# A change to a kernel

A Trainium2 kernel in raw Bass. Each change is traced through the code before it is run; then its result is given, and at the end why.

## The inputs

From the reference program:

~~~python
D_MODEL = 1024
BATCH = 1
SEQ = 512
DEPTH = 1
CHUNK = 64
Q_BLOCK = 128
ROPE_THETA = 500000.0
EPS = 1e-6
NEG = -1e30
MLA_HEADS = 8
MLA_Q_LORA = 384
MLA_KV_LORA = 256
MLA_NOPE = 64
MLA_ROPE = 32
MLA_V = 64
DSA_HEADS = 8
DSA_HEAD_DIM = 64
DSA_ROT = DSA_HEAD_DIM // 4
IDX_HEADS = 8
IDX_DIM = 64
IDX_ROT = IDX_DIM // 4
DSA_TOPK_MAX = 256
N_GROUPS = 8
EXPERTS_PER_GROUP = 4
N_EXPERTS = N_GROUPS * EXPERTS_PER_GROUP
EXPERT_FF = 256
TOPK_IN_GROUP = 2
IN_SIZES = (
    MLA_Q_LORA,
    MLA_KV_LORA,
    MLA_ROPE,
    DSA_HEADS * DSA_HEAD_DIM,
    DSA_HEADS * DSA_HEAD_DIM,
    DSA_HEADS * DSA_HEAD_DIM,
    IDX_HEADS * IDX_DIM,
    IDX_DIM,
    IDX_HEADS,
    D_MODEL,
    D_MODEL,
)
IN_WIDTH = sum(IN_SIZES)
DEPTH_2 = 2
HEAD_DIM = 128
ROT_DIM = HEAD_DIM // 4
DIL_PAIRS = ((128, 1), (512, 4), (2048, 16))
N_GROUPS_2 = len(DIL_PAIRS)
A_HEADS = D_MODEL // HEAD_DIM
A_WIDTH = A_HEADS * HEAD_DIM
A_QKV = N_GROUPS_2 * A_WIDTH
B_KEY = 128
B_VAL = 128
def setup_inputs(seed=0):
    out = dict(first_inputs(seed))
    for name, value in second_inputs(seed + 1).items():
        if name != "x":
            out[name + "_2"] = value
    return out
def setup_inputs(seed=0):
    import zlib
    import numpy as np
    out = dict(_drawn_inputs(seed))
    spreads = {}
    factors = {'mla_q_norm_g': 3.529,
     'mla_kv_norm_g': 2.89,
     'b_router_group': 4.009,
     'b_router_expert': 4.466,
     'q_gain_a_2': 8.0,
     'k_gain_a_2': 8.0,
     'mem_norm_gain_2': 8.0,
     'mem_q_gain_2': 8.0,
     'mem_k_gain_2': 8.0,
     'o_gain_b_2': 8.0}
    for name, (base, spread) in spreads.items():
        noise = np.random.default_rng([zlib.crc32(name.encode()), seed]).standard_normal(out[name].shape)
        drawn = base * np.exp(spread * noise) if base else spread * noise
        out[name] = __import__('jax').numpy.asarray(drawn.astype(out[name].dtype))
    for name, factor in factors.items():
        out[name] = (out[name] * factor).astype(out[name].dtype)
    return out
~~~

## The kernel

This version passes the check below. Parts that the changes do not touch are left out, as marked.

~~~python
from contextlib import ExitStack
import numpy as np
import concourse.bass as bass
from concourse import mybir
F32 = mybir.dt.float32
F32R = mybir.dt.float32r
I32 = mybir.dt.int32
ALU = mybir.AluOpType
ACT = mybir.ActivationFunctionType
AX = mybir.AxisListType
P = 128
T, D = 512, 1024
NT, KD = T // P, D // P
# ... lines 14 to 26 left out
MH = 4
# ... lines 28 to 30 left out
def shape_constants():
    parts, at, n = [], {}, 0
    def add(name, a):
        nonlocal n
        a = np.ascontiguousarray(a, np.float32).reshape(P, -1)
        at[name] = (n, a.shape[1])
# ... lines 37 to 76 left out
    return np.concatenate(parts, 1), at, (base_end, moe_end, dil_end, n)
CONST, CAT, (C_BASE, C_MOE, C_DIL, C_ALL) = shape_constants()
def build(nc, A, out):
    ctx = ExitStack()
    with ctx:
# ... lines 82 to 84 left out
        def S(name):
            if name not in sems:
                sems[name] = ctx.enter_context(nc.semaphore(name))
            return sems[name]
# ... lines 89 to 99 left out
        ACC = [pb[:, i, :] for i in range(4)]
# ... lines 101 to 146 left out
        CH = {}
        def chunk(name, srcs, n, at, k, per, nt=NT, mem=False, order=None):
# ... lines 149 to 158 left out
            chunks.append(dict(first=first, count=k // per, n=n, at=at, per=per, nt=nt, mem=mem))
# ... lines 160 to 204 left out
        def gate_chunks(l, w, c0, w_out):
            for i in THIRDS[l] if l == 0 else ():
                chunk(f"gate{l}{i}", [w[:, :, c0 + 512 * i:c0 + 512 * i + 512]], 512, 0, 8, 2)
            for i in range(2):
                chunk(f"fin{l}{i}", [tiled(w_out)[:, :, 512 * i:512 * i + 512]], 512, 8, 12, 2,
                      order=[4 * i + k for i in THIRDS[l] for k in range(4)])
        THIRDS = ((0, 2, 1), (2, 0, 1))
# ... lines 212 to 220 left out
        GATES = THIRDS[1][:1], THIRDS[1][1:]
        memory_chunks(1, w_b[:, :, 3072:3584])
        for hh in range(2):
# ... lines 224 to 226 left out
            for i in GATES[hh]:
                chunk(f"gate1{i}", [w_b[:, :, 3584 + 512 * i:4096 + 512 * i]], 512, 0, 8, 2)
# ... lines 229 to 242 left out
        def raw_slot(p):
            if p in HELD:
                return held[HELD.index(p)][:, 0:slot_cols(p)]
            return wraw[:, ring_at(p) % RAW, 0:slot_cols(p)]
        def raw_loaded(p):
            if p in HELD:
                return raw_held[HELD.index(p)], 96
# ... lines 250 to 274 left out
        for hh in range(2):
# ... lines 276 to 293 left out
        acc_free = [S(f"acc_free{t}") for t in range(NT)]
# ... lines 295 to 349 left out
        rs_perm = stat(4)
# ... lines 351 to 359 left out
        def mla_unit(i):
            h, qt = i // NT, i % NT
            kw = P * (qt + 1)
            return dict(q=qaT[0:96, h, qt * P:qt * P + P], k=kaT[0:96, h, 0:kw], mask=cmask[:, 512 - kw:512], scale=96 ** -0.5,
                        kw=kw, v=[v_a[:, b, 64 * h:64 * h + 64] for b in range(qt + 1)],
                        dv=64, o=o_tok[:, qt, 64 * h:64 * h + 64], sb=att_s_sb, pt=att_pt)
        def dsa_unit(i):
# ... lines 367 to 370 left out
            return dict(q=qkbT[r0:r0 + 64, h // 2, qt * P:qt * P + P], k=qkbT[r0:r0 + 64, 4 + h // 2, 0:kw], mask=mask, scale=0.125,
# ... lines 372 to 375 left out
        before, iota_g, iota_s, empty, tok1, mod4, by4 = (const(k, c_moe, C_BASE) for k in ("before", "iota_g", "iota_s", "empty", "tok1",
                                                                                            "mod4", "by4"))
# ... lines 378 to 431 left out
        mix = take(6144, NT, 1536)
# ... lines 433 to 436 left out
        held = [view(at + 1024 * i, 1024) for at, n in ((mem_at + 2304, 2), (gen_at, 2), (big_at + 2048, 2)) for i in range(n)]
# ... lines 438 to 476 left out
        res2 = view(l2_0 + (C_DIL - C_MOE) + 896, 4096, NT, D)
        gla_at = n_arena - (C_ALL - C_DIL) - 160
        top[0] = gla_at
        c_gla = take(C_ALL - C_DIL)
        lmask, seg = (const(k, c_gla, C_DIL) for k in ("lmask", "seg"))
        lmask = lmask.rearrange("p (l c) -> p l c", c=P)
        og = take(P)
        lbl = take(16, 2, 8)
        lb = take(8)
        lb1 = take(8)
        top[0] = l2_0
        at_ltok = top[0]
        l_tok = take(2048, NT, 512)
        lA = l_tok.rearrange("p a b -> p (a b)").rearrange("p (s t) -> p s t", s=NT)
        at_lq = top[0]
        lq = take(2048, 4, T)
        lk = take(2048, 4, T)
        lf = take(2048, 4, T)
        lv = take(2048, NT, 512)
        G64 = take(2048, 4, T)
# ... lines 497 to 503 stand in the diff
        far = [small[:, far_at + 16 * i:far_at + 16 * i + 16].rearrange("p (h b) -> p h b", h=4) for i in range(4)]
        lA_at = top[0]
        assert lA_at + 2048 <= gla_at
        lAs = [view(lA_at, 2048, NT, T), lA]
        diags = [view(at, 2560, NT, 640)[:, :, 0:P] for at in (lA_at, at_ltok)]
        def halves(a, half):
            v = a.rearrange("p (n s c) -> p n s c", s=2, c=half)
            return v[:, :, 0, :], v[:, :, 1, :]
        def AT_perm(a, k):
            return a[:, k, :].rearrange("p (r t q) -> p t q r", r=4, t=NT)
        def dil_unit(hd, r):
            b = hd % 2
            q = lambda g: qT[:, b, g, r * P:r * P + P]
            sc = lambda g: q_rs[b][:, r, g:g + 1]
            return dict(s=[(DS[0], q(0), kT[:, b, 0, :], wmask[:, (3 - r) * P:(7 - r) * P], sc(0)),
                           (DS[1], q(1), kT[:, b, 1, r * P:r * P + P], dmask[:, 0:P], sc(1)),
                           (DS[2], q(2), kT[:, b, 2, r * P:r * P + P], dmask[:, P:2 * P], sc(2))],
                        v=[v2[:, b, c, 0:P] for c in range(4)] + [v2[:, b, r, P:2 * P], v2[:, b, r, 2 * P:3 * P]],
                        o=mix[:, r, P * hd:P * hd + P], U=AU["dil"] + NT * hd + r)
        DS = [SC[0], SC[1][:, 0:P], SC[1][:, P:2 * P]]
        D_OUT = SC[1][:, 2 * P:3 * P]
        def attention_step(i):
            return ("scores", "probs", "output")[i % 3], i // 3
        AHEAD = 3
# ... lines 528 to 535 stand in the diff
        BESIDE_DSA = tiles_of("gb0", "gb1")
        left = tiles_of("qkvb0", "qkvb1")[8:]
        BESIDE_MLA = [left[3 * (i // NT) + i % NT - 1] if i % NT else None for i in range(8 * NT)]
        def halving(m):
            return 9 * (m // 10) + max(m % 10, 1) - 1
        def mem_pair(l, i):
            h, q = i // 2, 2 * (i % 2)
            return dict(q=[qmT[:, h, P * t:P * t + P] for t in (q, q + 1)], k=kmT[:, h, :],
                        scale=ns[f"qm{l}"]["rs"].rearrange("p (q h) -> p h q", h=MH)[:, h, q:q + 2],
                        v=[vm[l][:, b, P * h:P * h + P] for b in range(2)],
                        o=[mix[:, t, 1024 + P * h:1152 + P * h] for t in (q, q + 1)], sb=ms_sb[i % 2], pt=mpt[i % 2])
        pair = lambda a: [a[:, MEM * u:MEM * u + MEM] for u in range(2)]
        pair_mx = [att_mx[:, 2 * i:2 * i + 2] for i in range(2)]
        pair_rl = [att_mx[:, 4 + 2 * i:6 + 2 * i] for i in range(3)]
        pair_nm = [att_nm[:, 2 * i:2 * i + 2] for i in range(2)]
        pair_l = [att_l[:, 2 * i:2 * i + 2] for i in range(2)]
        NEXT = ("qd0", "fl0")
        BESIDE_MEM = [[tiles_of(nm)[8 + i - i // 4] if i % 4 < 3 else None for i in range(8)] for nm in NEXT]
        block = ctx.enter_context(nc.Block())
        NORMS = (("n1", 4, 0, 0), ("cq", 4, 0, 0), ("ckv", 4, 0, 0), ("mem0", 2, 2, 0), ("ffn", 8, 0, 0),
                 ("n2", 8, 0, 0), ("km0", 0, 8, 2), ("qm0", 0, 0, 4), ("mem1", 2, 2, 0), ("n3", 4, 4, 0), ("km1", 0, 8, 2),
# ... lines 557 to 560 left out
        def so_far(name, what, n):
            return sum(row[what] for row in NORMS[:ORDER.index(name)]) + n
# ... lines 563 to 585 left out
        def wait_acc(eng, j, t):
            c = chunks[j]
            if t == c["nt"] - 1:
                eng.wait_ge(piece_used, c["first"] + c["count"])
            else:
                eng.wait_ge(acc_ready, readies[j] + t + 1)
# ... lines 592 to 598 left out
        def wait_read(eng, name, t):
            eng.wait_ge(acc_free[t], bank_uses[CH[name]][t] + 1)
# ... lines 601 to 607 left out
        def _(pool):
# ... lines 609 to 613 left out
            def rope(x1, x2, cos, sin, tmp, shape):
                n = int(np.prod(shape))
                v = [tmp[:, i * n:i * n + n].rearrange("p (t h c) -> p t h c", t=shape[0], h=shape[1]) for i in range(4)]
# ... lines 617 to 645 left out
            for last, tok, n in (("idx0", idx0, 4), ("idx1", idx1, 5), ("qkvb0", q_tok, 8), ("qkvb1", k_tok, 8)):
# ... lines 647 to 652 left out
                if last == "idx0":
                    link(r)
                    continue
# ... lines 656 to 720 left out
            pool.wait_ge(norm_rt, ORDER.index("n2") + 1)
# ... lines 722 to 748 left out
            for hh in range(2):
                wait_tp_read(pool, f"ql{hh}", 4)
                pool.memset(lA, 0.0).then_inc(S("lA_zero"), 1)
                for n in range(36 * hh, 36 * hh + 36):
                    half = 1 << n % 9
                    e2, q2 = halves(kq[n % 5], half)[1], halves(lq[:, n // 9 % 4, :], half)[1]
# ... lines 755 to 763 left out
        def _(act):
# ... lines 765 to 777 left out
            def evac(name, dst, func=ACT.Copy, scale=1.0, fed=False, rows=None, row_scale=None):
# ... lines 779 to 781 left out
                for t in range(chunks[j]["nt"]):
# ... lines 783 to 789 left out
                    act.activation(d, src, func, scale=scale if row_scale is None else row_scale[:, t:t + 1]).then_inc(acc_free[t], 1)
                if not fed:
                    after(j)
            def hi(name, i, dst, src, gain=None):
                act.wait_ge(tp_ready, TPU[name] + i + 1)
                act.activation(dst, src, ACT.Copy, scale=1.0 if gain is None else gain).then_inc(act_hi, 1)
            def tcopy(name, i, dst, src, scale=1.0):
                u = TPU[name] + i
                act.wait_ge(tp_ready, u + 1)
                act.activation(dst, src, ACT.Copy, scale=scale).then_inc(tp_free[u % 2], 1)
# ... lines 800 to 805 left out
            def root(name, c):
                act.wait_ge(norm_ms, ORDER.index(name) + 1)
                act.activation(c["rt"], c["ms"], ACT.Sqrt).then_inc(norm_rt, 1)
            def memory_heads(l, tiles):
                U0 = AU[f"mat{l}"]
                def exponentials(i):
# ... lines 812 to 815 left out
                    for s, x in enumerate(pair(SC[U % 2])):
                        e = act.activation(pair(u["sb"])[s], x, ACT.Exp, bias=pair_nm[U % 2][:, s:s + 1], scale=u["scale"][:, s:s + 1],
                                           accum_out=pair_l[U % 2][:, s:s + 1])
                    e.then_inc(att_p, 1)
                def out_of_psum(i):
# ... lines 821 to 823 left out
                    for s in range(2):
                        o = act.activation(u["o"][s], TP[tu % 2][:, P * s:P * s + P], ACT.Copy, scale=pair_rl[U % 3][:, s:s + 1])
# ... lines 826 to 836 left out
            def attention_beside(name, unit, n, tiles, ended, first, kept):
                U0 = AU[name]
                def out_of_psum(i):
# ... lines 840 to 842 left out
                    act.activation(u["o"], TP[tu % 2][:, 0:u["dv"]], ACT.Copy, scale=att_rl[:, U % 4:U % 4 + 1]
                                   ).then_inc(tp_free[tu % 2], 1)
                for i in range(n + 1):
# ... lines 846 to 851 left out
                    if first <= i < first + NT:
                        t = i - first
                        wait_acc(act, CH[ended], t)
                        act.activation(kept[:, t, :], ACC[t], ACT.Copy, scale=n1_rs[:, t:t + 1]).then_inc(acc_free[t], 1)
# ... lines 856 to 876 left out
            def memory_stage(l):
# ... lines 878 to 882 left out
                        if k % 2:
                            feed(chunks[j]["first"] + k // 2 + SPL)
                    evac(f"mkv{l}1", lambda t: vm[l][:, t, :], fed=True)
                head_norm(f"km{l}", f"mkv{l}0", km_tok[l], 2, ns[f"km{l}"], msq)
                j = CH[f"qm{l}"]
                during(j)
                if l == 0:
                    act.wait_ge(S("rs_perm"), 1)
                for t in range(NT):
                    wait_acc(act, j, t)
                    act.activation(qm_tok[:, t, :], ACC[t], ACT.Copy, scale=1.0 if l else rs_perm[:, t:t + 1]).then_inc(acc_free[t], 1)
                    tcopy(f"km{l}", t, kmT[:, t, :], tb(f"km{l}", t)[:, 0:MEM])
                after(j)
                head_norm(f"qm{l}", f"qm{l}", qm_tok, NT, ns[f"qm{l}"], msq)
                for q in range(2):
                    feed(chunks[CH[NEXT[l]]]["first"] + q + SPL)
                for h in range(MH):
                    tcopy(f"qm{l}", h, qmT[:, h, :], tb(f"qm{l}", h))
                memory_heads(l, BESIDE_MEM[l])
            def gate_out(l, c, tmp):
                j = CH[f"gate{l}{THIRDS[l][c]}"]
# ... lines 904 to 915 stand in the diff
                for k in ks:
                    hi(f"y{l}{c}", k, AT_hi[:, (8 + 4 * c + k) % 12, :], tb(f"y{l}{c}", k))
            act.dma_start(base0, A["const"][:, 0:C_BASE]).then_inc(S("consts"), 16)
            for at, src in ((0, A["norm_mix_g"][0]), (8, A["mla_q_norm_g"][0]), (11, A["mla_kv_norm_g"][0]), (13, A["norm_ffn_g"][0]),
                            (21, A["norm_gain_2"][0]), (29, A["norm_gain_2"][1]), (37, A["mem_norm_gain_2"][0]),
                            (45, A["mem_norm_gain_2"][1]), (53, A["final_norm_g"])):
                rows = src.rearrange("(k p) -> k p", p=P)
                act.dma_start(gain_rows[at:at + rows.shape[0], :], rows).then_inc(S("gains_in"), 16)
            def x_square(t):
                act.wait_ge(S(f"x_in{t}"), 16)
                sumsq(xr[:, t, :], work[:, 0:1024], ns["n1"]["ss"][:, t:t + 1], "n1", t)
            x_square(0)
            x_square(1)
            act.wait_ge(S("gains_t"), 1)
            act.activation(gains[:, 0:61], SC[0][:, 0:61], ACT.Copy).then_inc(S("gains_ready"), 1)
            act.wait_ge(S("gains_ready"), 1)
            for k in range(KD):
                hi("n1", k, AT_hi[:, k, :], tb("n1", k), g_mix[:, k:k + 1])
                if k in (1, 2, 4, 5):
                    feed((1, 2, 4, 5).index(k))
                if k in (2, 4):
# ... lines 937 to 974 left out
            for t in range(NT):
                wait_acc(act, CH["qkvb1"], t)
                act.activation(k_tok[:, t, :], ACC[t], ACT.Copy, scale=n1_rs[:, t:t + 1]).then_inc(acc_free[t], 1)
# ... lines 978 to 985 left out
            for i in range(8):
# ... lines 987 to 989 left out
                if 3 <= i < 3 + NT:
                    wait_acc(act, j, i - 3)
                    act.activation(v_tok[:, i - 3, :], ACC[i - 3], ACT.Copy, scale=n1_rs[:, i - 3:i - 2]).then_inc(acc_free[i - 3], 1)
            after(j)
            for n in range(24):
# ... lines 995 to 998 left out
                act.activation(rel[n % 2][:, 0:kw], SC[n % 2][:, 0:kw], ACT.Relu, scale=0.125).then_inc(S("idx_relu"), 1)
                if n:
                    nm, q, t = BESIDE_INDEX[n - 1]
                    if nm == "ga0" and q == 3:
                        wait_acc(act, CH["ga0"], t)
                        act.activation(y1[:, t, 0:512], ACC[t], ACT.Sigmoid, scale=n1_rs[:, t:t + 1]).then_inc(acc_free[t], 1)
# ... lines 1005 to 1009 left out
            for t in range(NT):
                wait_acc(act, j, t)
                act.activation(y1[:, t, 512:1024], ACC[t], ACT.Sigmoid, scale=n1_rs[:, t:t + 1]).then_inc(acc_free[t], 1)
# ... lines 1013 to 1018 left out
            for k in range(4):
                hi("ob", k, AT_hi[:, 8 + k, :], tb("ob", k))
                wait_acc(act, CH["gb1"], k)
                act.activation(gb[1][:, k, :], ACC[k], ACT.Copy, scale=n1_rs[:, k:k + 1]).then_inc(acc_free[k], 1)
# ... lines 1023 to 1069 left out
            def gathered(g, i):
                act.wait_ge(tp_ready, TPU["moe"] + 2 * g + i + 1)
                for k in range(4):
                    r = act.activation(xg_hi[g % 2][:, 4 * i + k, :], tb("moe", 2 * g + i)[:, k * P:k * P + P], ACT.Copy,
                                       scale=g_moe[:, 4 * i + k:4 * i + k + 1])
                r.then_inc(act_hi, 1)
            def silu(n):
# ... lines 1077 to 1081 left out
                act.activation(sg_sb[n % 2], ACC[n % 2][:, 0:FF], ACT.Silu, scale=slot_rs[:, n // EPG:n // EPG + 1]).then_inc(S("silu"), 1)
# ... lines 1083 to 1111 left out
            with act.If(act.value_load(flag[0:1, 0:1], min_val=0, max_val=T) > 0):
                for k in range(KD):
                    act.wait_ge(S("gen_t"), k + 1)
                    act.activation(h2T[:, k, :], TP[k % 2], ACT.Copy, scale=g_ffn[:, k:k + 1]).then_inc(S("gen_h"), 1)
                with act.Fori(0, NGRP * EPG) as e:
                    act.wait_ge(S("gen_gu"), e + 1)
                    act.wait_ge(S("gen_hid"), e + 1)
                    act.activation(gen_sil[:, 0, :], ACC[0], ACT.Silu)
                    act.activation(gen_sil[:, 1, :], ACC[1], ACT.Silu).then_inc(S("gen_silu"), 1)
# ... lines 1121 to 1132 left out
            for k in range(KD):
# ... lines 1134 to 1138 left out
                if k == 5:
                    for t in range(2):
                        wait_acc(act, j, t)
                        act.activation(vm[0][:, t, :], ACC[t], ACT.Copy).then_inc(acc_free[t], 1)
                        feed(chunks[j]["first"] + 2 + t + SPL)
                    act.wait_ge(norm_ms, ORDER.index("n2") + 1)
# ... lines 1145 to 1150 left out
            for hd in range(9):
                for i in range(12):
                    step, r = attention_step(i)
                    if hd:
# ... lines 1155 to 1160 left out
                        elif step == "output":
                            act.wait_ge(att_o, U + 1)
                            act.wait_ge(att_r, U + 1)
                            act.activation(u["o"], D_OUT, ACT.Copy, scale=att_rl[:, U % 4:U % 4 + 1]).then_inc(att_done, 1)
                    nm, q = "qkv"[i // 4], i % 4
                    if hd == 8:
                        if q == 3:
                            gate_out(0, i // 4, silu_sb)
                        if i == 6:
                            gated_hi(0, 0, (0, 1))
                        feed(chunks[CH[f"gate0{THIRDS[0][i // 4]}"]]["first"] + q + SPL)
                        if i == 6:
                            gated_hi(0, 0, (2, 3))
                        continue
                    j = CH[f"{nm}d{hd}"]
                    n = 2 * hd + i // 4
                    if q == 3:
                        for t in range(NT):
                            wait_acc(act, j, t)
                            if nm == "v":
                                act.activation(v2[:, hd % 2, t, :], ACC[t][:, 0:384], ACT.Copy, scale=rs_perm[:, t:t + 1]).then_inc(acc_free[t], 1)
                            else:
                                if t >= 2 or n:
                                    act.wait_ge(S("qk_red"), NT * n + t - 1)
                                act.activation(sqs[t % 2], ACC[t][:, 0:384], ACT.Square, scale=rs_perm[:, t:t + 1]).then_inc(S("qk_sq"), 1)
# ... lines 1186 to 1211 left out
            root("n3", ns["n3"])
            act.wait_ge(S("mid_out2"), 16 * NT)
            act.wait_ge(norm_xs, so_far("n3", 2, NT))
            evac("mkv10", lambda t: km_tok[1][:, t, :])
            memory_stage(1)
            end_phase(act, "ACT")
            act.wait_ge(S("lb_in"), 1)
            act.activation(lb, lbl[:, 1, :], ACT.Sigmoid)
            act.activation(lb1, lbl[:, 1, :], ACT.Sigmoid, scale=-1.0).then_inc(S("lb_ready"), 1)
            def squares(hh):
                act.wait_ge(S("gl_od"), 4 * hh + 4)
                for t in range(NT):
                    act.activation(lsq[hh][t], mix[:, t, 512 * hh:512 * hh + 512], ACT.Square).then_inc(S("gla_sq"), 1)
            def squares_root(hh):
                act.wait_ge(S("gla_ms"), hh + 1)
                cols = slice(16 * hh, 16 * hh + 16)
                act.activation(gl_n["rt"][:, cols], gl_n["ms"][:, cols], ACT.Sqrt).then_inc(S("gla_rt"), 1)
            for hh in range(2):
                if hh:
                    act.wait_ge(S("gl_o"), 4)
# ... lines 1232 to 1237 stand in the diff
                    act.activation(lf[:, i, :], TP[u % 2], ACT.Sigmoid)
                    act.activation(lk[:, i, :], TP[u % 2], ACT.Sigmoid, scale=-1.0).then_inc(tp_free[u % 2], 1)
                act.wait_ge(S("lf_in"), hh + 1)
                act.activation(lf, lf, ACT.Ln).then_inc(S("lf_done"), 1)
                act.activation(lnk, lk, ACT.Ln).then_inc(S("lf_done"), 1)
                evac(f"ql{hh}", lambda t: l_tok[:, t, :])
                act.wait_ge(S("gl_L"), 4 * hh + 4)
                if hh:
                    squares(0)
                for i in range(4):
                    tcopy(f"ql{hh}", i, lq[:, i, :], tb(f"ql{hh}", i))
                if hh:
                    squares_root(0)
                feed(chunks[CH[f"vl{hh}"]]["first"] + SPL)
                def decay(n):
                    act.wait_ge(S("gl_e"), n + 1)
                    if n % 9 == 6:
                        (d1, d2), (_, second) = halves(kq[n % 5], 64), halves(G64[:, n // 9 % 4, :], 64)
                        act.activation(d2, second, ACT.Exp)
                        act.activation(d1, d1, ACT.Exp).then_inc(S("gl_x"), 1)
                        return
                    act.activation(kq[n % 5], kq[n % 5], ACT.Exp).then_inc(S("gl_x"), 1)
                for n in range(36 * hh, 36 * hh + AHEAD):
                    decay(n)
                def head_out(H):
                    act.wait_ge(S("gl_o"), H + 1)
                    act.activation(mix[:, :, P * H:P * H + P], TP[H % 2].rearrange("p (t c) -> p t c", t=NT),
                                   ACT.Copy).then_inc(S("gl_od"), 1)
                steps = tile_steps(hh)
                for n in range(36 * hh, 36 * hh + 36):
                    if n % 36 >= AHEAD:
                        decay(n)
                    if n in (37, 38):
                        gated_hi(1, 0, range(2 * n - 74, 2 * n - 72))
                    if n % 36 == 7:
                        if hh:
                            act.wait_ge(S("gla_red"), NT)
# ... lines 1275 to 1291 stand in the diff
            j = CH["fin10"]
            for q in range(4):
                if q == 2:
                    gated_hi(1, 2)
                feed(chunks[j]["first"] + q + SPL)
            during(j, 4)
            after(j)
            during(CH["fin11"])
            after(CH["fin11"])
        @block.vector
        def _(dve):
            chain, los = [0], [0]
            def link(ins):
                chain[0] += 1
                ins.then_inc(S("dve_step"), 1)
                dve.wait_ge(S("dve_step"), chain[0])
            def feed(p):
                if p >= NP or lo_by_pool(p):
                    return
                dve.wait_ge(hi_done, p + 1)
                dve.tensor_tensor(w_slot(wlo, p, p % SPL), raw_slot(p), w_slot(whi, p, p % SPL).bitcast(F32),
# ... lines 1313 to 1332 left out
            def mean(name, c, width):
                dve.tensor_scalar(c["ms"], c["ss"], 1.0 / width, EPS, ALU.mult, ALU.add).then_inc(norm_ms, 1)
                dve.wait_ge(norm_rt, ORDER.index(name) + 1)
                link(dve.reciprocal(c["rs"], c["rt"]))
            def fold(name, width):
# ... lines 1338 to 1340 left out
                dve.wait_ge(norm_rt, ORDER.index(name) + 1)
# ... lines 1342 to 1365 left out
            def queries_norm(l):
# ... lines 1367 to 1370 left out
                dve.wait_ge(norm_rt, ORDER.index(name) + 1)
                link(dve.reciprocal(c["rs"], c["rt"]))
            def memory_heads(l, tiles):
                U0 = AU[f"mat{l}"]
                def maxima(i):
# ... lines 1376 to 1378 left out
                    dve.scalar_tensor_tensor(pair_nm[U % 2], pair_mx[U % 2], -1.0, u["scale"], ALU.mult, ALU.mult).then_inc(att_m, 1)
# ... lines 1380 to 1395 left out
            def attention_beside(name, unit, n, tiles, between):
                U0 = AU[name]
                def maxima(i):
# ... lines 1399 to 1402 left out
                    link(dve.tensor_tensor_reduce(u["sb"][U % len(u["sb"])][:, 0:kw], SC[U % 2][:, 0:kw], u["mask"], u["scale"],
# ... lines 1404 to 1422 left out
            def accumulate(name, dst, fed=0):
                j = CH[name]
                during(j, fed)
                for t in range(NT):
                    wait_acc(dve, j, t)
                    d = dst(t)
                    dve.tensor_tensor(d, ACC[t][:, :], d, ALU.add).then_inc(acc_free[t], 1)
                after(j)
            def memory_norm(l):
                row_norm(f"mem{l}", 2, D, lambda t: memx[l][:, t, :])
            def memory_lo(l, ks=range(KD)):
                for k in ks:
                    lo(f"mem{l}", k, AT_mem_lo[:, k, :], tb(f"mem{l}", k)[:, 0:MEM], AT_mem_hi[:, k, :], g_mem[l][:, k:k + 1])
            def memory_stage(l):
                name = f"n{l + 2}"
                j = CH[f"mkv{l}1"]
                for k in range(KD) if l else ():
                    lo(name, k, AT_lo[:, k, :], tb(name, k), AT_hi[:, k, :], g_n2[l][:, k:k + 1])
                    if k % 2:
                        feed(chunks[j]["first"] + k // 2 + SPL)
                keys_norm(l)
                flow(f"qm{l}")
                queries_norm(l)
                for q in range(2):
                    feed(chunks[CH[NEXT[l]]]["first"] + q + SPL)
                memory_heads(l, BESIDE_MEM[l])
            def gate(l, c, tmp):
                i = THIRDS[l][c]
                if l == 0 and i == 1:
# ... lines 1452 to 1463 stand in the diff
                    lo(f"y{l}{c}", k, AT_lo[:, r, :], tb(f"y{l}{c}", k), AT_hi[:, r, :])
            dve.sem_inc(S("gen_y"), 8)
            dve.sem_inc(S("gen_hid"), 1)
            dve.sem_inc(S("gen_add"), 2)
            dve.wait_ge(S("gains_ready"), 1)
            dve.tensor_tensor(g_n2[0], g_n2[0], g_fin, ALU.mult).then_inc(S("g_both"), 1)
            for k in range(KD):
                lo("n1", k, AT_lo[:, k, :], tb("n1", k), AT_hi[:, k, :], g_mix[:, k:k + 1])
                if k in (1, 2, 4, 5):
                    feed((1, 2, 4, 5).index(k))
            fold("n1", D)
            flow("cqkv0")
            flow("cqkv1")
            j = CH["idx0"]
            for k in range(3):
                lo("cq", k, AT_lo[:, 8 + k, :], tb("cq", k), AT_hi[:, 8 + k, :], g_cq[:, k:k + 1])
                if k:
                    feed(chunks[j]["first"] + k - 1 + SPL)
            fold("cq", 384)
            feed(chunks[j]["first"] + 2 + SPL)
# ... lines 1484 to 1537 left out
            for name in ("ga1", "oa0", "oa1"):
                j = CH[name]
                for q in range(1 if name == "ga1" else 0, chunks[j]["count"]):
                    if name[0] == "o" and q == chunks[j]["count"] - 1:
                        for t in range(NT):
# ... lines 1543 to 1545 left out
                            dve.tensor_tensor(y, ACC[t][:, :], y, ALU.mult).then_inc(acc_free[t], 1)
# ... lines 1547 to 1558 left out
            for i in range(2):
# ... lines 1560 to 1564 left out
                for t in range(NT):
                    wait_acc(dve, j, t)
                    b = gb[i][:, t, :]
                    dve.tensor_tensor(b, ACC[t][:, :], b, ALU.mult).then_inc(acc_free[t], 1)
# ... lines 1569 to 1581 left out
            for t in range(NT):
                wait_acc(dve, CH["out0"], t)
                dve.tensor_tensor(x1[:, t, 0:512], ACC[t][:, :], x1[:, t, 0:512], ALU.add).then_inc(acc_free[t], 1)
# ... lines 1585 to 1590 left out
            for t in range(NT):
                wait_acc(dve, CH["out1"], t)
                dve.tensor_tensor(x1[:, t, 512:1024], ACC[t][:, :], x1[:, t, 512:1024], ALU.add).then_inc(acc_free[t], 1)
# ... lines 1594 to 1753 left out
            for k in range(KD):
# ... lines 1755 to 1765 left out
                if k == 5:
                    for q in (2, 3):
                        feed(chunks[j]["first"] + q + SPL)
                    dve.wait_ge(norm_rt, ORDER.index("n2") + 1)
# ... lines 1770 to 1786 left out
            dve.tensor_copy(rs_perm, SC[0][:, 0:4]).then_inc(S("rs_perm"), 1)
# ... lines 1788 to 1800 left out
            for hd in range(9):
                for i in range(12):
                    step, r = attention_step(i)
                    if hd:
# ... lines 1805 to 1808 left out
                        if step == "scores":
                            dve.wait_ge(att_s, U + 1)
                            at = 0
                            for g, (src, _, keys, mask, scale) in enumerate(u["s"]):
                                w = keys.shape[1]
                                ins = dve.tensor_tensor_reduce(d_s[:, at:at + w], src[:, 0:w], mask, scale, LOW,
                                                               ALU.add, ALU.max, mx[:, g:g + 1])
                                at += w
# ... lines 1817 to 1822 left out
                    if hd == 8:
                        if q == 3:
                            gate(0, i // 4, silu_sb)
                        if i == 6:
                            gated_lo(0, 0, (0, 1))
                        feed(chunks[CH[f"gate0{THIRDS[0][i // 4]}"]]["first"] + q + SPL)
                        if i == 6:
                            gated_lo(0, 0, (2, 3))
                        continue
                    j = CH[f"{nm}d{hd}"]
                    n = 2 * hd + i // 4
                    if q == 3 and nm != "v":
                        if n:
                            dve.wait_ge(tp_ready, TPU[f"dq_{hd}" if nm == "k" else f"dk_{hd - 1}"] + 3)
                        for t in range(NT):
# ... lines 1838 to 1840 left out
                            dve.scalar_tensor_tensor(qk_t[:, t, :].rearrange("p (g c) -> p g c", g=3),
                                                     ACC[t][:, 0:384].rearrange("p (g c) -> p g c", g=3), rs_perm[:, t:t + 1],
                                                     qkg[:, :, i // 4, :], ALU.mult, ALU.mult).then_inc(acc_free[t], 1)
# ... lines 1844 to 1872 left out
            dve.wait_ge(S("gla_in"), 64)
            dve.tensor_tensor(lbl[:, 1, :], lbl[:, 1, :], lbl[:, 0, :], ALU.subtract).then_inc(S("lb_in"), 1)
            memory_stage(1)
            end_phase(dve, "DVE")
            dve.wait_ge(S("lb_ready"), 1)
            four = lambda a: a.rearrange("p (t c) -> p t c", t=NT)
            def heads_norm(hh):
                cols = slice(16 * hh, 16 * hh + 16)
                ss = gl_n["ss"][:, cols]
                for t in range(NT):
                    dve.wait_ge(S("gla_sq"), NT * hh + t + 1)
                    dve.tensor_reduce(ss[:, 4 * t:4 * t + 4], lsq[hh][t].rearrange("p (h c) -> p h c", h=4), AX.X, ALU.add
                                      ).then_inc(S("gla_red"), 1)
                dve.wait_ge(S("gla_red"), NT * hh + NT)
                dve.tensor_scalar(gl_n["ms"][:, cols], ss, 1.0 / HD, EPS, ALU.mult, ALU.add).then_inc(S("gla_ms"), 1)
            def heads_root(hh):
                cols = slice(16 * hh, 16 * hh + 16)
                dve.wait_ge(S("gla_rt"), hh + 1)
                link(dve.reciprocal(gl_n["rs"][:, cols], gl_n["rt"][:, cols]))
            def heads_scaled(hh, n):
                t, h = n // 4, n % 4
# ... lines 1894 to 1901 stand in the diff
                    after(CH["fl0"])
                wait_tp_read(dve, f"fl{hh}", 4)
                for i in range(4):
                    H = 4 * hh + i
                    dve.tensor_scalar(lf[:, i, :], lf[:, i, :], lb1[:, H:H + 1], lb[:, H:H + 1], ALU.mult, ALU.add)
                    r = dve.tensor_scalar(lk[:, i, :], lk[:, i, :], lb1[:, H:H + 1], 1e-37, ALU.mult, ALU.max)
                r.then_inc(S("lf_in"), 1)
                dve.wait_ge(S("lf_done"), 2 * hh + 1)
                dve.wait_ge(S("lf_in"), hh + 1)
                for h in range(4):
                    link(dve.tensor_tensor_scan(G64[:, h, :], seg, lf[:, h, :], 0.0, ALU.mult, ALU.add))
                    if h == 0:
                        dve.wait_ge(S("lf_done"), 2 * hh + 2)
                    dve.tensor_tensor(lL[:, h, :], lnk[:, h, :], G64[:, h, :], ALU.subtract).then_inc(S("gl_L"), 1)
                four_of = seg_end.rearrange("p h (b j) -> p h b j", j=4)
                k2, q2, k4, q4 = (f.rearrange("p h (b s) -> p h b s", b=2) for f in far)
                dve.tensor_copy(k2[:, :, :, 1], four_of[:, :, :, 1])
                dve.tensor_tensor(k2[:, :, :, 0], four_of[:, :, :, 0], four_of[:, :, :, 1], ALU.add)
                dve.memset(far[1], 0.0)
                link(dve.memset(far[3], 0.0))
                dve.tensor_copy(q2[:, :, :, 1], four_of[:, :, :, 2])
# ... lines 1923 to 1930 left out
                def exponents(n):
# ... lines 1932 to 1935 left out
                    keys, late = halves(lL[:, h, :], half)[0], halves(G64[:, h, :], half)[1]
                    if half <= 64:
                        ref = halves(G64[:, h, :], half)[0][:, :, half - 1:half].broadcast_to([P, T // (2 * half), half])
# ... lines 1939 to 1974 left out
                    heads_norm(0)
                feed(chunks[CH[f"vl{hh}"]]["first"] + SPL)
                for n in range(first, end):
                    if n + AHEAD < end:
                        exponents(n + AHEAD)
                    H = n // 9
                    if n % 9 == 0:
                        dve.wait_ge(S("lA_zero"), hh + 1 + H % 2)
                        if H >= 2:
                            dve.wait_ge(S("gl_o"), H - 1)
                        collect(10 * H)
                    collect(10 * H + n % 9 + 1)
                    if n == 36:
                        heads_root(0)
                    if 36 <= n < 52:
                        r = heads_scaled(0, n - 36)
                        if n == 51:
                            link(r)
                    if n in (37, 38):
                        gated_lo(1, 0, range(2 * n - 74, 2 * n - 72))
# ... lines 1995 to 2002 stand in the diff
            heads_norm(1)
            heads_root(1)
# ... lines 2005 to 2011 stand in the diff
                    gated_lo(1, 2)
                feed(chunks[j]["first"] + q + SPL)
            dve.wait_ge(S("res3"), 16)
            accumulate("fin10", lambda t: res3[:, t, 0:512], 4)
            accumulate("fin11", lambda t: res3[:, t, 512:1024])
        @block.tensor
        def _(pe):
            PASSES = lambda ah, al, bh, bl: ((ah, bh), (ah, bl), (al, bh))
            def project_piece(name, i):
                for t in range(chunks[CH[name]]["nt"]):
                    project_tile(name, i, t)
            def project_tile(name, i, t):
                j = CH[name]
                c = chunks[j]
                n, per, nt = c["n"], c["per"], c["nt"]
                p = c["first"] + i
                if t == 0:
                    pe.wait_ge(lo_done[p % SPL], p // SPL + 1)
                if i == 0 and bank_uses[j][t]:
                    pe.wait_ge(acc_free[t], bank_uses[j][t])
                for kk in range(per):
                    kc = i * per + kk
                    cols = slice(t * P, t * P + P)
                    ah, al = ((AT_mem_hi[:, kc, cols], AT_mem_lo[:, kc, cols]) if c["mem"] else
                              (AT_hi[:, (c["at"] + kc) % 12, cols], AT_lo[:, (c["at"] + kc) % 12, cols]))
# ... lines 2037 to 2053 left out
            def transposes(name, i, blocks, place=None):
# ... lines 2055 to 2057 left out
                at = 0
                for t, b in enumerate(blocks):
                    if place:
                        tr = pe.transpose(place(TP[u % 2], t), b, ident)
                    else:
                        tr = pe.transpose(TP[u % 2][0:b.shape[1], at:at + P], b, ident)
                    at += P
# ... lines 2065 to 2070 left out
            def memory_heads(l, tiles):
# ... lines 2072 to 2084 left out
                def output(i):
                    u, U, tu = mem_pair(l, i), U0 + i, TPU[name] + i
                    pe.wait_ge(att_c, copies(U) + 1)
                    for s in range(2):
                        for b in range(2):
                            at = P * (2 * s + b)
                            mm = pe.matmul(TP[tu % 2][:, P * s:P * s + P], u["pt"][:, at:at + P], u["v"][b], start=b == 0, stop=b == 1)
# ... lines 2092 to 2132 left out
            def read_all(name):
                for t in range(chunks[CH[name]]["nt"]):
                    wait_read(pe, name, t)
# ... lines 2136 to 2152 left out
                        project_tile(*tiles[before + k])
                for i in range(3):
                    ready(name, (2 * i, 2 * i + 1))
                    project_piece(f"qm{l}", i)
                ready(name, (6, 7))
                last_queries(l)
            def last_queries(l):
                pe.wait_ge(norm_xs, so_far(f"km{l}", 2, 8))
                for t in range(NT):
                    project_tile(f"qm{l}", 3, t)
                    transposes(f"km{l}", t, [km_tok[l][:, s, P * t:P * t + P] for s in range(2)])
            def memory_attention(l):
                for q in range(2):
                    project_piece(NEXT[l], q)
                read_all(f"qm{l}")
                for h in range(MH):
                    transposes(f"qm{l}", h, [qm_tok[:, t, P * h:P * h + P] for t in range(NT)])
                wait_tp_read(pe, f"km{l}", MH)
                wait_tp_read(pe, f"qm{l}", MH)
                read_all(f"mkv{l}1")
                if l == 0:
# ... lines 2174 to 2183 stand in the diff
            def ready(name, units):
                for k in units:
                    u = TPU[name] + k
                    pe.wait_ge(tp_free[u % 2], u // 2 + 1)
            def n1_t(k):
                transposes("n1", k, [xr[:, t, P * k:P * k + P] for t in range(NT)])
            def cq_t(k):
                transposes("cq", k, [cqkv[:, t, P * k:P * k + P] for t in range(NT)])
            pe.wait_ge(S("consts"), 16)
            pe.wait_ge(S("gains_in"), 144)
            pe.transpose(SC[0][:, 0:61], gain_rows[0:61, :], ident[0:61, 0:61]).then_inc(S("gains_t"), 1)
            for t in range(NT):
                pe.wait_ge(S(f"x_in{t}"), 16)
            for k in range(4):
                n1_t(k)
            for i in range(4):
                ready("n1", (2 * i, 2 * i + 1))
                for t in range(NT):
                    project_tile("cqkv0", i, t)
                    if i < 2 and t % 2:
                        n1_t(4 + 2 * i + t // 2)
            project("cqkv1")
            project_piece("idx0", 0)
            read_all("cqkv0")
            read_all("cqkv1")
# ... lines 2209 to 2228 left out
            read_all("uk")
# ... lines 2230 to 2235 left out
            read_all("uv")
# ... lines 2237 to 2310 left out
            for s in range(4 * NT):
# ... lines 2312 to 2314 left out
                elif s < 12:
                    if s == 8:
                        read_all("out0")
# ... lines 2318 to 2324 left out
            read_all("out1")
# ... lines 2326 to 2484 left out
            for hd in range(9):
                for i in range(12):
                    step, r = attention_step(i)
                    if hd:
# ... lines 2489 to 2502 left out
                        else:
                            if r == 0:
                                read_all(f"vd{hd - 1}")
# ... lines 2506 to 2509 left out
                    if hd == 8:
                        for t in range(NT):
                            project_tile(f"gate0{THIRDS[0][i // 4]}", i % 4, t)
                            if i == 6 and t % 2:
                                gated_t(0, 0, (t - 1, t))
                        continue
# ... lines 2516 to 2542 left out
            for hh in range(2):
# ... lines 2544 to 2550 left out
                for nm, following in (("f", "q"), ("q", "v")):
                    project_piece(f"{following}l{hh}", 0)
                    read_all(f"{nm}l{hh}")
# ... lines 2554 to 2559 left out
                steps = tile_steps(hh)
                for h in range(4):
                    H = 4 * hh + h
                    for i in range(10):
# ... lines 2564 to 2566 left out
                        if i == 0:
                            k, q = lk[:, h, :], lq[:, h, :]
# ... lines 2569 to 2588 left out
                        for at, name, q, t in steps:
                            if at == 10 * h + i:
                                if at == 7 and t == 0:
                                    read_all(f"vl{hh}")
# ... lines 2593 to 2607 left out
                    mm.then_inc(S("gl_o"), 1)
# ... lines 2609 to 2641 left out
~~~

## The check

Each version is built for the chip and then run in the instruction-level simulator with its race detector on. The run must end, and the outputs must be finite and agree with the reference within bounds. A version can fail by a data race, a semaphore race, a deadlock, NaN or inf, wrong values, a read of memory that it has not written, or a refusal by the build. The simulator fills memory that was never written with NaN and refuses most reads of bytes that still belong to an earlier tile. The race detector takes semaphore waits and drains, with what follows from them, as order. Queue order serves between TensorE's matmuls and transposes, except in the row-tile case below; on another engine it does not order a compute instruction's write after an earlier compute instruction's read, whatever the distance. It also counts as data races, when nothing orders them, two engines on one PSUM bank and 32-partition quadrant, reads included; two matmuls from different row tiles of one tiling mode into one bank and quadrant; and two Pool instructions in which different Q7 cores both read or both write the same 16 partitions, the cores being counted from each operand's start partition. A wait on an engine's compute instruction covers its earlier compute instructions. Most reads of SBUF or PSUM bytes last written under another tensor's name are refused, padding included.

## Change 1, to the kernel above

~~~diff
--- before.py
+++ after.py
@@ -497,7 +497,9 @@
         kq = [take(T) for _ in range(5)]
         res3 = view(at_lq + 2048, 4096, NT, D)
         lsq = [[lv[:, t, :] for t in range(NT)], kq[0:NT]]
+        silu_a = [lk[:, 0, :], lq[:, 0, :], lf[:, 0, :], G64[:, 0, :]]
         silu_b = [lq[:, t, :] for t in range(3)] + [G64[:, 0, :]]
+        gate_tmp = (silu_a, silu_a, silu_b)
         lnk = lv
         lL = lf
         seg_end = G64.rearrange("p h (j c) -> p h j c", c=64)[:, :, :, 63]
@@ -528,8 +530,10 @@
         def tile_steps(hh):
             values = [(s // 2, f"vl{hh}", 1 + s // NT, s % NT) for s in range(3 * NT)]
             pairs = [(f"gate1{i}", q, t) for i in GATES[hh] for q in range(4) for t in range(NT)]
-            at = lambda s: 7 + s * 27 // 15 if hh == 0 else 7 + s * 13 // 15 if s < 16 else 24 + (s - 16) * 12 // 15
+            at = lambda s: 7 + s * 27 // 15 if hh == 0 else 7 + s * 29 // 31
             return values + [(at(s),) + step for s, step in enumerate(pairs)]
+        def gates_ended(hh, n):
+            return [(THIRDS[1].index(int(name[-1])), t) for m, name, q, t in tile_steps(hh) if hh and 7 <= m < 24 and q == 3 and halving(m) == n % 36]
         def tiles_of(*names):
             return [(nm, q, t) for nm in names for q in range(chunks[CH[nm]]["count"]) for t in range(NT)]
         BESIDE_INDEX = tiles_of("ga0", "ga1")[:24]
@@ -904,12 +908,14 @@
                 for t in range(NT):
                     n = NT * c + t
                     wait_acc(act, j, t)
-                    if l == 1 and c < 2:
-                        act.activation(ACC[t], ACC[t], ACT.Silu).then_inc(S("silu_in"), 1)
-                        continue
-                    if l == 0 and n >= 2:
+                    if n >= 2:
                         act.wait_ge(S("gated0"), n - 1)
-                    act.activation(tmp[n % len(tmp)], ACC[t][:, :], ACT.Silu, scale=1.0 if l else rs_perm[:, t:t + 1]).then_inc(acc_free[t], 1)
+                    act.activation(tmp[n % len(tmp)], ACC[t][:, :], ACT.Silu, scale=rs_perm[:, t:t + 1]).then_inc(acc_free[t], 1)
+            def gate_tanh(c, t):
+                wait_acc(act, CH[f"gate1{THIRDS[1][c]}"], t)
+                if c and t == 0:
+                    act.wait_ge(S("gated1"), NT * c)
+                act.activation(gate_tmp[c][t], ACC[t], ACT.Tanh, scale=0.5).then_inc(S("tanh"), 1)
             def gated_hi(l, c, ks=range(4)):
                 if c == 1:
                     wait_used(act, f"gate{l}{THIRDS[l][2]}")
@@ -1232,6 +1238,8 @@
                 evac(f"fl{hh}", lambda t: l_tok[:, t, :], fed=hh == 0)
                 if hh == 0:
                     after(CH["fl0"])
+                else:
+                    act.wait_ge(S("gated1"), NT)
                 for i in range(4):
                     u = TPU[f"fl{hh}"] + i
                     act.wait_ge(tp_ready, u + 1)
@@ -1275,17 +1283,18 @@
                         evac(f"vl{hh}", lambda t: lv[:, t, :], fed=True)
                     if n % 9 == AHEAD + 1 and n % 36 > 9:
                         head_out(n // 9 - 1)
-                    if hh and n % 36 == halving(steps[27][0]) + 2:
-                        gate_out(1, 1, None)
+                    for c, t in gates_ended(hh, n - 1):
+                        gate_tanh(c, t)
                     for m, name, q, t in steps:
                         if t == NT - 1 and n % 36 == min(halving(m) + 4, 35):
                             feed(chunks[CH[name]]["first"] + q + SPL)
                 if hh == 0:
-                    gate_out(1, 0, None)
+                    for t in range(NT):
+                        gate_tanh(0, t)
                 else:
                     gated_hi(1, 1)
-                    act.wait_ge(S("gl_o"), 7)
-                    gate_out(1, 2, silu_b)
+                    for t in range(NT):
+                        gate_tanh(2, t)
                 head_out(4 * hh + 3)
             squares(1)
             squares_root(1)
@@ -1452,12 +1461,17 @@
                     dve.wait_ge(att_done, outs(AU["dil"] + 32))
                 for t in range(NT):
                     m = mix[:, t, 512 * i:512 * i + 512]
-                    if l == 1 and c < 2:
-                        dve.wait_ge(S("silu_in"), NT * c + t + 1)
-                        dve.tensor_tensor(m, m, ACC[t], ALU.mult).then_inc(acc_free[t], 1)
-                        continue
                     wait_read(dve, f"gate{l}{i}", t)
                     dve.tensor_tensor(m, m, tmp[(NT * c + t) % len(tmp)], ALU.mult).then_inc(S(f"gated{l}"), 1)
+            def gate_a(c, t):
+                u = gate_tmp[c][t]
+                dve.wait_ge(S("tanh"), NT * c + t + 1)
+                dve.scalar_tensor_tensor(u, u, 1.0, ACC[t], ALU.add, ALU.mult).then_inc(acc_free[t], 1)
+            def gate_b(c, t):
+                i = THIRDS[1][c]
+                m = mix[:, t, 512 * i:512 * i + 512]
+                wait_read(dve, f"gate1{i}", t)
+                dve.scalar_tensor_tensor(m, m, 0.5, gate_tmp[c][t], ALU.mult, ALU.mult).then_inc(S("gated1"), 1)
             def gated_lo(l, c, ks=range(4)):
                 for k in ks:
                     r = (8 + 4 * c + k) % 12
@@ -1894,8 +1908,10 @@
                 m = mix[:, t, 512 * hh + P * h:512 * hh + P * h + P]
                 return dve.scalar_tensor_tensor(m, m, gl_n["rs"][:, 16 * hh + n:16 * hh + n + 1], og, ALU.mult, ALU.mult)
             for hh in range(2):
-                if hh:
-                    gate(1, 0, None)
+                for t in range(NT) if hh else ():
+                    gate_a(0, t)
+                for t in range(NT) if hh else ():
+                    gate_b(0, t)
                 if hh:
                     flow("fl1")
                 else:
@@ -1995,8 +2011,10 @@
                     if H == 7 and n % 9 in (6, 7):
                         gated_lo(1, 1, range(2 * (n % 9) - 12, 2 * (n % 9) - 10))
                     steps = tile_steps(hh)
-                    if hh and n % 36 == halving(steps[27][0]) + 1:
-                        gate(1, 1, None)
+                    for c, t in gates_ended(hh, n - 1):
+                        gate_a(c, t)
+                    for c, t in gates_ended(hh, n - 2):
+                        gate_b(c, t)
                     for m, name, q, t in steps:
                         if t == NT - 1 and n % 36 == min(halving(m) + 4, 35):
                             feed(chunks[CH[name]]["first"] + q + SPL)
@@ -2005,7 +2023,10 @@
             for n in range(16):
                 r = heads_scaled(1, n)
             link(r)
-            gate(1, 2, silu_b)
+            for t in range(NT):
+                gate_a(2, t)
+            for t in range(NT):
+                gate_b(2, t)
             j = CH["fin10"]
             for q in range(4):
                 if q == 2:
@@ -2174,10 +2195,7 @@
                     pe.wait_ge(S("rs_perm"), 1)
                 memory_heads(l, BESIDE_MEM[l])
             def gated_t(l, c, ks=range(4)):
-                if l == 1 and c < 2:
-                    read_all(f"gate1{THIRDS[1][c]}")
-                else:
-                    pe.wait_ge(S(f"gated{l}"), NT * (c if l == 0 else 0) + NT)
+                pe.wait_ge(S(f"gated{l}"), NT * c + NT)
                 for k in ks:
                     cols = slice(512 * THIRDS[l][c] + P * k, 512 * THIRDS[l][c] + P * k + P)
                     transposes(f"y{l}{c}", k, [mix[:, t, cols] for t in range(NT)])
~~~

### Trace

1. Hunks in order.
   - Line 497: adds `silu_a` = row 0 of `lk`, `lq`, `lf`, `G64`, plus `gate_tmp`.
   - Line 528: new `at(s)` for `hh == 1`, and `gates_ended`.
   - Line 904: `gate_out` keeps only the layer-0 form. `gate_tanh` writes tanh(ACC/2) to SBUF and increments `tanh`.
   - Line 1232: ACT waits `gated1` ≥ 4 before the `lf`/`lk` writes of `hh` 1.
   - Line 1275: per-tile tanh replaces `gate_out(1, …)`, and the `gl_o` ≥ 7 wait goes.
   - Line 1452: `gate_a` (PSUM read, frees the bank) and `gate_b` (multiplies `mix`, increments `gated1`).
   - Lines 1894, 1995, 2005: their DVE call sites.
   - Line 2174: `gated_t` always waits `gated{l}`.

2. Arithmetic. silu(x) = x·sigmoid(x) = 0.5·x·(1 + tanh(x/2)). `gate_a` forms (u + 1.0)·ACC and `gate_b` forms (m·0.5)·u. The old layer-1 scale was 1.0, so the values agree. `gate_a` has one PSUM input, `ACC[t]`, within the VectorE limit of one that the Trainium skill's PSUM page gives. ACT reads PSUM and writes SBUF. Operands are legal and values stay finite.

3. `gates_ended` by hand for `hh` 1.
   - Gate10 is s = 0..15. Its q = 3 tiles are s = 12..15, where s·29//31 = 11, 12, 13, 14, so m = 18, 19, 20, 21.
   - `halving` gives 16, 17, 18, 18.
   - Gate11's q = 3 tiles fall at m = 33..36 and are excluded by `m < 24`. The `vl1` tiles have m ≤ 5 and are excluded by `7 <= m`, so `name[-1]` is only parsed for gates.
   - ACT runs tanh(1,0) at local n = 17, (1,1) at 18, and (1,2), (1,3) at 19. DVE runs `gate_a` at the same n and `gate_b` at 18, 19, 20, 20. Every tile is visited once and in the same order on both engines, so `tanh` counts 5..8 match NT·c+t+1. With `hh` 0 the list is empty.

4. Does this per-tile interleaving deadlock? ACT at n = 17 has already done `decay(17)` and waits PE step 18, which appears to need halving 16. At 18 it waits step 19 (halving 17), and at 19 steps 20 and 21 (halving 18). DVE supplied those exponents three iterations earlier. DVE at n = 17 collects step 19, then waits `tanh` ≥ 5, which ACT reaches after `decay(17)`. No cycle here.

5. Bank reuse. Gate11 q = 0 is s = 16..19, at steps 21, 22, 23, 24.
   - Step 21 waits `acc_free[0]` from `gate_a(1,0)` at DVE n = 17. DVE collects step 21 only at n = 18.
   - Step 22 needs `gate_a(1,1)` from n = 18, and step 22 is collected at n = 19.
   - Steps 23 and 24 need the n = 19 calls and are collected at n = 20 and 21.
   Each free precedes the collect that depends on it.

6. Weight feeding. The new end steps per piece are 9, 13, 17, 21, 24, 28, 32, 36, so feeds come at n = 12, 15, 19, 22, 25, 29, 32, 35. Gate11's first piece now starts at step 21 instead of 24. If `SPL` were 2, that piece would be fed at n = 19, after DVE had collected step 22. The value of `SPL` is left out. However, the old schedule put gate10 q = 2 at step 13 with its feed at n = 12, after the collect of step 14, which the same value would also have blocked. The start also primes four pieces through `feed((1, 2, 4, 5).index(k))`. With 3 or 4 the feeding piece for gate11 q = 0 is gate10 q = 1 (n = 15) or an earlier one. The later pieces, at steps 25, 29 and 33, have more room. This closes by count.

7. First use of `silu_a` (c = 0, end of `hh` 0). ACT writes row 0 of four buffers after `wait_acc` on steps 28..34. Who still reads row 0?
   - PE uses `lk`/`lq` row 0 at head 0, i = 0, earlier in its order.
   - Pool reads `lq` row 0 for n = 0..8. PE's later steps consume that output; the exact wait is in left-out lines.
   - DVE reads `lL` and `G64` row 0 in exponents 0..8, covered by ACT's `gl_e` waits.
   - ACT itself read `G64` row 0 in `decay(6)`. Queue order does not protect that read, but the following `gl_x` increment feeds Pool, then PE, then the bank that ACT waits on. So it is ordered through semaphores.

8. Row 0 rewritten for `hh` 1. ACT's sigmoids into `lf`, `lk` and its later copies into `lq` follow `act.wait_ge(S("gated1"), NT)`, so `gate_b`'s reads are done. DVE reads `G64` row 0 in `gate_b(0,3)` and then overwrites it with the scan on its own queue. Between them stands `dve.wait_ge(S("lf_done"), 2 * hh + 1)`, whose increment ACT issues after its `gated1` wait. The write-after-read is ordered.
   Startup dependency: DVE's `gate_a(0,t)` precedes `flow("fl1")`, so PE's fl1 banks become free, and `gated1` needs nothing of fl1. No cycle.

9. `gate_a` to `gate_b` on DVE is a read after write. `wait_read(dve, f"gate1{i}", t)` waits `acc_free[t]`, which that same `gate_a` increments. It holds for all twelve tiles.

10. Second use (c = 1, `hh` 1). At n = 17..19 row 0 belongs to head 4, whose last halving is local 8, and PE has passed step 18. The same chains as in step 7 close it. ACT's Ln read of `lk` is ordered by `lf_done`, DVE's `gl_L` and ACT's wait. `mix[:, t, 0:512]` is scaled up to n = 51, where `link(r)` waits, and `gate_b(1,0)` comes at n = 54.

11. `res3` is a view at `at_lq + 2048`, over `lk` and `lf`, and `silu_a` now writes there. Its load wait is left out. Any load that respects `lL`, read by exponents(71) at DVE n = 68, comes after `gate_b(1,3)` at n = 56. The last gate uses `silu_b`, which lies in `lq` and `G64`, outside `res3`.

12. Removed `gl_o` ≥ 7 (c = 2). The targets are `lq` rows 0..2 and `G64` row 0. PE read `lq` row 2 at step 20, and Pool reads it through halving 26, consumed by step 29. `wait_acc` on gate11 requires step 33 or later, so head 2 is behind it. `gated1` ≥ 8 orders the c = 1 temporaries in `lq` and `G64` row 0. The `gl_o` wait is not needed.

13. End. The gate11 banks are now freed by DVE after `heads_root(1)`. Its inputs come from `head_out(7)`, `squares(1)` and `squares_root(1)`, none of which needs `gate_a(2)`. `mm.then_inc(S("gl_o"), 1)` sits in the head loop, before the fin10 work. PE's `gated_t` thresholds 4, 8, 12 match `gated1`, and 8 is reached at DVE n = 56, ahead of `gated_lo(1, 1)` at local n = 33.

14. Weighing. No printed line gives a failure. The riskiest new access is `gate_b(0,3)`'s read of `G64` row 0 before the DVE scan rewrites it, closed by the `gated1` to `lf_done` chain. The residual risk is a left-out wait or the feed spacing, which would show as a hang or a race. The forecast is a pass.

Verdict before the run: it passes the check (chance of passing: 83 in 100).

### Result

The version passed the check. It also gave the right result on a Trainium2 chip.

## Why change 1 passed

A near version deadlocked:

~~~text
DeadlockException: Deadlock detected!
simulate(): machine quiescent with 29 timeline(s) still parked — deadlock:
  core 0 I-1213: parked on SemWait { wait: SyncWait { sync_type: semaphore, id: 114, ant_name: Some("lo_done1"), wait_mode: sem_ge_imm, wait_value: Some(105), wait_reg: None }, receive_overhead_ns: 0 }
  core 0 I-1849: parked on SemWait { wait: SyncWait { sync_type: semaphore, id: 184, ant_name: Some("gl_x"), wait_mode: sem_ge_imm, wait_value: Some(4), wait_reg: None }, receive_overhead_ns: 35 }
[cut]
~~~

From that version to this one:

~~~diff
--- before.py
+++ after.py
@@ -1289,4 +1289,5 @@
                         if t == NT - 1 and n % 36 == min(halving(m) + 4, 35):
                             feed(chunks[CH[name]]["first"] + q + SPL)
+                if hh == 0:
                     for t in range(NT):
                         gate_tanh(0, t)
~~~

The place where the near version broke is where ACT waits for the first gate in the first half. `gate_tanh(0, t)` begins with `wait_acc`, and gate12's q = 3 tiles are placed at steps 28, 30, 32 and 34. Those steps come late among the halving steps that ACT itself feeds through `decay(n)`. The line `if hh == 0:` closes the loop over n, so the four tanh calls run only after all 36 decays have been issued, and only in the first half.

The near version lacks that line. The `for t in range(NT)` loop then falls inside the n loop, and `else:` pairs with that loop. Before the loop ACT has issued `decay(0)` to `decay(2)`, so `gl_x` is 3. At n = 0 it waits for gate12's end and never reaches `decay(3)`. The message shows a wait for `gl_x` at 4, which is exactly that missing decay. The parked wait for `lo_done1` at 105 likely is for a weight piece that ACT no longer feeds; the message does not name the engines.

For the second gate, `gates_ended(hh, n - 1)` puts each tanh after the decay its tile needs. The rule, that a wait must not precede the issuer's own work it depends on, comes from the code.

The trace in hindsight. Step 4 decided it for the second gate: tiles at steps 18 to 21 map to halvings 16, 17, 18, 18, so ACT waits at local n = 17, 18, 19, 19 with `decay` already past them. For the first gate, step 7 gives steps 28 to 34 and places the calls at the "end of `hh` 0", but never tests what that placement prevents, which is the near version's hang. Steps 6, 7 and 11 rested partly on left-out lines (`SPL`, PE's waits, the `res3` load). The pass in the simulator settles the feed spacing and these orders for its detector; the chip run separately gave the right result.

To carry over. When a wait for another engine's late result is put in or beside a software-pipelined loop, check by indentation and trip count that the waiting engine has already issued every step that result needs, here `decay(3)` onward before `gate_tanh(0, t)`.
